# A change to a kernel

A Trainium2 kernel in raw Bass. Each change is traced through the code before it is run; then its result is given, and at the end why.

## The inputs

From the reference program:

~~~python
D_MODEL = 1024
BATCH = 1
SEQ = 512
DEPTH = 2
N_MEM = 256
NORM_EPS = 1e-6
NEG_INF = -1e30
ATTN_BLOCK = 128
LRU_WIDTH = 1024
LRU_BLOCKS = 16
LRU_BLOCK_DIM = LRU_WIDTH // LRU_BLOCKS
CONV_WIDTH = 4
LRU_C = 8.0
LRU_A_MIN = 0.9
LRU_A_MAX = 0.999
DIL_GROUPS = ((128, 1), (512, 4), (2048, 16))
DIL_HEADS = 4
DIL_HEAD_DIM = 128
DIL_WIDTH = DIL_HEADS * DIL_HEAD_DIM
DIL_QKV = len(DIL_GROUPS) * DIL_WIDTH
MEM_HEADS = 4
MEM_HEAD_DIM = 64
MEM_WIDTH = MEM_HEADS * MEM_HEAD_DIM
NSA_HEADS = 16
NSA_KV_GROUPS = 2
NSA_HEADS_PER_GROUP = NSA_HEADS // NSA_KV_GROUPS
NSA_HEAD_DIM = 64
NSA_WIDTH = NSA_HEADS * NSA_HEAD_DIM
NSA_KV = NSA_KV_GROUPS * NSA_HEAD_DIM
CMP_BLOCK = 32
CMP_STRIDE = 16
SLC_BLOCK = 64
SLC_TOP_N = 8
WIN_SIZE = 512
PHI_HIDDEN = 256
SEL_FORCE = 1e6
N_EVEN = (DEPTH + 1) // 2
N_ODD = DEPTH // 2
HAWK_IN_SPLITS = (LRU_WIDTH, LRU_WIDTH, DIL_QKV, DIL_QKV, DIL_QKV, DIL_WIDTH, MEM_WIDTH, MEM_WIDTH)
HAWK_IN = sum(HAWK_IN_SPLITS)
MEM_LEN = 256
def setup_inputs(seed=0):
    out = dict(first_inputs(seed))
    for name, value in second_inputs(seed + 1).items():
        if name != "x":
            out[name + "_2"] = value
    return out
def setup_inputs(seed=0):
    import zlib
    import numpy as np
    out = dict(_drawn_inputs(seed))
    spreads = {}
    factors = {'hawk_norm': 5.693,
     'hawk_gate_a_b': 8.0,
     'hawk_gate_x_b': 8.0,
     'hawk_mem_norm': 8.0,
     'nsa_norm': 7.273,
     'nsa_pe_k': 8.0,
     'nsa_pe_v': 2.949,
     'nsa_mem_norm': 8.0,
     'mem_2': 3.609,
     'lambda_q1_2': 4.649,
     'lambda_k1_2': 4.924,
     'lambda_q2_2': 8.0,
     'lambda_k2_2': 6.804,
     'diff_subln_g_2': 38.924,
     'w_mem_kv_2': 3.529,
     'w_br_mem_2': 3.528,
     'router_bias_2': 6.895}
    for name, (base, spread) in spreads.items():
        noise = np.random.default_rng([zlib.crc32(name.encode()), seed]).standard_normal(out[name].shape)
        drawn = base * np.exp(spread * noise) if base else spread * noise
        out[name] = __import__('jax').numpy.asarray(drawn.astype(out[name].dtype))
    for name, factor in factors.items():
        out[name] = (out[name] * factor).astype(out[name].dtype)
    return out
~~~

## The kernel

This version passes the check below. Parts that the changes do not touch are left out, as marked.

~~~python
import itertools
from collections import namedtuple
from contextlib import ExitStack, contextmanager
import concourse.bass as bass
import numpy as np
from concourse import mybir
F32 = mybir.dt.float32
F32R = mybir.dt.float32r
I32 = mybir.dt.int32
ALU = mybir.AluOpType
ACT = mybir.ActivationFunctionType
AX_X = mybir.AxisListType.X
P = 128
BANK = 512
SEQ = 512
TT = SEQ // P
D = 1024
DK = D // P
N_MEM = 256
MT = N_MEM // P
BIG = 1e30
LRU = 1024
CONV_W = 4
HAWK_COLS = dict(xa=0, za=1024, q=2048, k=3584, v=5120, zb=6656, qm=7168, zm=7424)
DIL_GROUPS, DIL_HEADS, DIL_HD = 3, 4, 128
MEM_HEADS, MEM_HD = 4, 64
# ... lines 27 to 29 left out
NSA_HEADS, NSA_GROUPS, NSA_HD = 16, 2, 64
# ... lines 31 to 33 left out
NSA_OUT = 1280
# ... lines 35 to 38 left out
N_EXPERTS, N_EGROUPS, PER_GROUP, D_FF = 16, 4, 4, 512
# ... lines 40 to 46 left out
def bag(**values):
    return namedtuple("Names", list(values))(**values)
class Chip:
    ps = ident = columns = w_slots = rotate = col = fetched = n_fetched = None
@contextmanager
def stage(nc, *names):
    sems, every, number = {}, [], next(stages)
    for name in names:
        base, _, n = name.partition("*")
# ... lines 56 to 58 left out
    with nc.Block() as block:
        yield block, bag(**sems)
# ... lines 61 to 64 left out
def Tensors(nc):
    with ExitStack() as stack:
        def make(name, shape, dtype=F32):
            t = stack.enter_context(nc.sbuf_tensor(f"{name}_{next(tensors_made)}", shape, dtype))
            places[t.name] = (nc, nc.sbuf_base - 4 * int(np.prod(shape[1:])))
            return t
        yield make
def flat(ap):
    return ap.rearrange("p a b -> p (a b)")
def one(t, index, parts=slice(0, P)):
    return t[parts, bass.ds(index, 1), :].rearrange("p a b -> p (a b)")
def pairs(eng, n, first=0):
# ... lines 77 to 92 left out
    return bag(hi=sb(f"{name}_hi", [P, k, n]), lo=sb(f"{name}_lo", [P, k, n]))
# ... lines 94 to 97 left out
def split(dve, hi, lo, rounded, at, done):
    dve.tensor_copy(as_r(hi), lo).then_inc(rounded, 1)
    dve.wait_ge(rounded, at)
    dve.tensor_tensor(as_r(lo), lo, as_r(hi).bitcast(F32), ALU.subtract).then_inc(done, 1)
def weight_part(m, slot):
    w = m.w_slots[slot]
    return w[:, 0:4, :], w[:, 4:8, :]
def rows_of(w, k0, ks, col, n):
    return w[k0 * P:(k0 + ks) * P, col:col + n].rearrange("(k p) n -> p k n", p=P)
def fetch_ahead(nc, m, pieces):
    with stage(nc) as (block, s):
        @block.sync
        def _(sp):
            for slot, src in enumerate(pieces):
                sp.dma_start(weight_part(m, slot)[1][:, 0:src.shape[1], 0:src.shape[2]], src).then_inc(m.fetched, 16)
    m.n_fetched += len(pieces)
def take_fetched(sp, m, loaded):
    sp.wait_ge(m.fetched, 16 * m.n_fetched)
# ... lines 116 to 127 stand in the diff
        low = job.get("low")
        return low is not None and (job["kind"] != "M" or low[j] is not None)
# ... lines 130 to 142 stand in the diff
        job = plan[n].job
        x, (hi, lo) = job.get("x", xT), weight_part(m, slot)
        bank = (4 * (n % 2) + j) * BANK
        kind, col, w, first_col, toks_of = job["kind"], j * P, job["width"], 0, [j]
        if kind == "M":
            kind, col, w = job["parts"][j]
            first_col, toks_of = col, range(TT)
        for at, t in enumerate(toks_of if kind == "N" else [0]):
            for k in range(4):
                row = 4 * slot + k
                if kind == "T":
                    ntok = job.get("ntok", SEQ)
                    cols = slice(col, col + P)
                    mm = three_passes(pe, ps[:, bank:bank + ntok], (hi[:, k, cols], lo[:, k, cols]),
                                      (x.hi[:, row, 0:ntok], x.lo[:, row, 0:ntok]), row == 0, row == DK - 1)
                else:
                    toks, cols = slice(t * P, (t + 1) * P), slice(first_col, first_col + w)
                    mm = three_passes(pe, ps[:, bank + at * w:bank + (at + 1) * w], (x.hi[:, row, toks], x.lo[:, row, toks]),
                                      (hi[:, k, cols], lo[:, k, cols]), row == 0 and at == 0,
# ... lines 162 to 193 stand in the diff
                for j in range(per):
                    work = angles.turned[:, (turn + j) % 2, :]
                    dve.wait_ge(s.rotated, turn + j + 1)
                    if turn + j >= 2:
                        dve.wait_ge(s.lo_taken, turn + j - 1)
                    dve.tensor_tensor(work, bank_of(n, j), angles.sin[:, :], ALU.mult).then_inc(s.crossed, 1)
                    dve.wait_ge(s.crossed, turn + j + 1)
                    dve.wait_ge(s.straight, turn + j + 1)
                    dve.tensor_tensor(work, raw[:, 4 * c + j, :], work, ALU.add).then_inc(s.summed, 1)
                    if j:
                        low_of_turned(raw, hi, scale, c, j - 1, turn)
                low_of_turned(raw, hi, scale, c, per - 1, turn)
            def low_of_turned(raw, hi, scale, c, j, turn):
                dve.wait_ge(s.hi_taken, turn + j + 1)
# ... lines 208 to 225 stand in the diff
                if n:
                    take_turned(n - 1)
# ... lines 228 to 243 stand in the diff
                        before = plan[n - 1]
                        for i in range(before.per):
                            pe.wait_ge(s.tile_taken, before.tile + i + 1)
# ... lines 247 to 278 stand in the diff
    return lambda act, bank, c, j: act.activation(
        dst[:, j, c * width:(c + 1) * width], bank, func)
def memory_kv(memT, w_kv, n_cols, KT, V):
    return [
        dict(w=w_kv, col=0, chunks=1, width=n_cols, kind="T", take=take_T(KT), x=memT, ntok=N_MEM),
        dict(w=w_kv, col=n_cols, chunks=1, width=n_cols, kind="N", take=take_N(V, width=n_cols), x=memT, ntok=N_MEM),
    ]
def to_columns(nc, m, src, tiles, dst, gain=None, pair=None):
    n = src.shape[2] // P
    width = tiles * P
    with stage(nc, "turned", "taken", "split") as (block, s):
        @block.tensor
        def _(pe):
            for k in range(n):
                if k >= 8:
                    pe.wait_ge(s.split if pair else s.taken, k - 7)
# ... lines 295 to 299 left out
        def _(act):
            for k in range(n):
                act.wait_ge(s.turned, k + 1)
                bank = m.ps[:, (k % 8) * BANK:(k % 8) * BANK + width]
                to = as_r(pair.hi[:, k, 0:width]) if pair else dst[k][:, 0:width]
                scale = 1.0 if gain is None else gain[:, k:k + 1]
                act.activation(to, bank, ACT.Copy, scale=scale).then_inc(s.taken, 1)
        if pair:
            @block.vector
            def _(dve):
                for k in range(n):
                    dve.wait_ge(s.taken, k + 1)
                    bank = m.ps[:, (k % 8) * BANK:(k % 8) * BANK + width]
                    dve.scalar_tensor_tensor(out=as_r(pair.lo[:, k, 0:width]), in0=bank,
                                             scalar=1.0 if gain is None else gain[:, k:k + 1],
                                             in1=as_r(pair.hi[:, k, 0:width]).bitcast(F32), op0=ALU.mult, op1=ALU.subtract).then_inc(s.split, 1)
# ... lines 316 to 322 left out
def rms_rows(nc, m, src, tiles, dst, eps):
    with Tensors(nc) as sb, stage(nc, "summed", "shifted", "rooted", "inverted") as (block, s):
# ... lines 325 to 329 left out
        def _(act):
            for t in range(tiles):
                act.activation(dst[:, t, :], src[:, t, :], ACT.Square, accum_out=sums[:, t:t + 1]).then_inc(s.summed, 1)
            act.wait_ge(s.shifted, 1)
            act.activation(root[:, 0:tiles], var[:, 0:tiles], ACT.Sqrt).then_inc(s.rooted, 1)
        @block.vector
        def _(dve):
            dve.wait_ge(s.summed, tiles)
            dve.tensor_scalar(var[:, 0:tiles], sums[:, 0:tiles], 1.0 / D, eps, ALU.mult, ALU.add).then_inc(s.shifted, 1)
            dve.wait_ge(s.rooted, 1)
            dve.reciprocal(inv[:, 0:tiles], root[:, 0:tiles]).then_inc(s.inverted, 1)
# ... lines 341 to 344 left out
def layer_norm_rows(nc, m, x, gain, shift):
    with Tensors(nc) as sb, stage(nc, "row_loaded", "totalled", "averaged", "centred", "squared", "shifted",
# ... lines 347 to 359 left out
        def _(sp):
            sp.dma_start(g[:, :], gain.partition_broadcast(P)).then_inc(s.row_loaded, 16)
            sp.dma_start(b[:, :], shift.partition_broadcast(P)).then_inc(s.row_loaded, 16)
        @block.scalar
        def _(act):
# ... lines 365 to 371 left out
            act.activation(root[:, :], var[:, :], ACT.Sqrt).then_inc(s.rooted, 1)
# ... lines 373 to 398 left out
def output_product(nc, m, yT, w, x, rescale=1.0, ahead=False):
    K = len(yT)
    steps = [(n, k0, ks) for n in range(2) for k0, ks in pieces_of(K)]
    per_half = len(steps) // 2
    with Tensors(nc) as sb, stage(nc, "weights_loaded*2", "rounded", "y_split", "weights_split", "read") as (block, s):
        hi = sb("y_hi", [P, K, SEQ])
# ... lines 405 to 429 left out
        def _(dve):
            done = 0
            def add(n):
                for t in range(TT):
                    dve.wait_ge(s.read, TT * ((n + 1) * per_half - 1) + t + 1)
                    cols = x[:, t, n * 512:(n + 1) * 512]
# ... lines 436 to 453 left out
    return bag(pieces=running(len(u["pieces"]) for u in units),
               chunks=running(len(u["chunks"]) for u in units),
               dve_copies=running(sum(c["by"] == "dve" for c in u["chunks"]) for u in units),
               act_copies=running(sum(c["by"] == "act" for c in u["chunks"]) for u in units),
               products=running(u.get("products") is not None for u in units),
               closed=running(u["closes"] for u in units),
               scaled=running(len(u["pieces"]) if u["scales"] else 0 for u in units),
               mixed=running(len(u["pieces"]) if u["mixes"] else 0 for u in units))
def piece(mms, at, n, col, stat=0, parts=1, ready=None):
    return bag(mms=mms, at=at, n=n, col=col, stat=stat, parts=parts, ready=ready)
def unit(kind, pieces, chunks, closes=True, scales=True, mixes=False, **more):
    return dict(more, kind=kind, pieces=pieces, chunks=chunks, closes=closes, scales=scales, mixes=mixes)
def column_attention(nc, m, units, n_sets, lag, n_buf, n_slots, mode, tables=None, finish_by="dve", minus_lam=None,
                     zero_rows=(), zeros=None):
    ps = m.ps
# ... lines 469 to 472 left out
    width = 1280
# ... lines 474 to 476 left out
    with Tensors(nc) as sb, stage(nc, "scores_ready", "scanned", "spread_found", "exp_done", "factors_done", "weighed", "scaled",
# ... lines 478 to 480 left out
        for _ in range(n_buf + 2 - 6):
# ... lines 482 to 513 left out
        def _(sp):
            for rows in zero_rows:
                sp.dma_start(rows.rearrange("(b p) d -> p b d", p=P),
                             zeros[:, :].unsqueeze(1).broadcast_to([P, MAX_BLOCKS, D])).then_inc(s.cleared, 16)
            if zero_rows:
                sp.wait_ge(s.cleared, 16 * len(zero_rows))
# ... lines 520 to 650 left out
                        dve.tensor_copy(key_place(k, c), ps[:, c["at"]:c["at"] + c["n"]]).then_inc(s.copied_dve, 1)
# ... lines 652 to 667 left out
        def _(act):
            def exponent(k):
                u = units[k]
                slot = k % n_slots
                if u["kind"] == "plain":
                    wait_room(act, k)
                for n, p in enumerate(u["pieces"]):
# ... lines 675 to 680 left out
                    else:
                        for i in range(p.parts):
                            at = p.stat + i
                            ins = act.activation(part(p, e(k, p), i), part(p, score_ap(p), i), ACT.Exp,
                                                 bias=ntop[:, slot, at:at + 1], accum_out=total[:, slot, at:at + 1])
# ... lines 686 to 710 left out
        def _(pool):
            def build(head):
                if head >= 2:
                    pool.wait_ge(s.scanned, tables["free"](head, cnt))
                tables["build"](pool, head).then_inc(s.tabled, 1)
            def build_quad(q):
                if q >= 2:
                    pool.wait_ge(s.scanned, tables["free_quad"](q, cnt))
                quads(pool, q).then_inc(s.quad_tabled, 1)
            def scale(k):
                u = units[k]
                w = wt[:, k % n_slots, :]
                for n, p in enumerate(u["pieces"]):
                    if u["kind"] == "cmp":
                        blocks = e(k, p).rearrange("p (a n) -> p a n", n=32)
# ... lines 726 to 753 left out
def causal_chunks(base, first="dve", second="dve", third="act"):
    def turns(j):
# ... lines 756 to 768 left out
def memory_columns(nc, m, heads, hd, score_mms, value_of, finish):
    per = P // hd
    units = []
    for h in range(heads):
        base = 1024 * (h % 2)
        units.append(unit(
# ... lines 775 to 777 left out
            [dict(by="dve" if j else "act", at=2048 + j * 512, n=512, dst=j * 512,
                  turns=[(t * N_MEM + j * P, 2048 + j * 512 + t * P) for t in range(TT)]) for j in range(MT)],
# ... lines 780 to 782 left out
    column_attention(nc, m, units, 2, 2, 3, 3, "alone")
def gated_by(yT, first=0):
    return lambda dve, bank, n: dve.tensor_tensor(yT[:, first + n, :], bank, yT[:, first + n, :], ALU.mult)
def memory_jobs(qms, kms, vm, w_kv, memT, qm_job):
    qms_, kms_ = stack_halves(qms, 2, MEM_HD ** -0.5), twice_halves(kms, 2)
    return [
        dict(w=w_kv, col=0, chunks=1, width=256, kind="T", take=kms_.hi, low=kms_.low, x=memT, ntok=N_MEM),
        dict(w=w_kv, col=256, chunks=1, width=256, kind="N", x=memT, ntok=N_MEM,
             take=lambda act, bank, c, j: act.activation(
                 vm[:, j, :, :].rearrange("p a (b d) -> p a b d", d=64)[:, :, 0:3:2, :],
                 bank.rearrange("p (a b d) -> p a b d", a=2, b=2), ACT.Copy)),
        dict(qm_job, take=qms_.hi, low=qms_.low),
    ]
def memory_heads_64(nc, m, qms, kms, vm, yT, first):
# ... lines 797 to 864 stand in the diff
                    else:
# ... lines 866 to 900 stand in the diff
        lruT = sb("lru_T", [P, DK, SEQ])
        w = a["hawk_w_in"][0]
        def job(name, chunks, width, kind, take, skip=0):
            return dict(w=w, col=HAWK_COLS[name] + skip, chunks=chunks, width=width, kind=kind, take=take)
        fetch_ahead(nc, m, job_pieces(job("xa", 2, 512, "T", None)))
        with Tensors(nc) as sb1:
            rows = sb1("rows", [P, TT, D])
            rms_rows(nc, m, x, TT, rows, NORM_EPS)
            to_columns(nc, m, rows, TT, None, m.col["hawk_norm"], xT)
        restT = sb("rest_T", [P, DIL_HEADS + 2, SEQ])
        with Tensors(nc) as sb1:
            xa = sb1("xa", [P, DK, 3 + SEQ])
            qms = sb1("qm_stack", [P, MEM_HEADS, SEQ])
            kms = sb1("km_twice", [P, MEM_HEADS, 2, N_MEM])
            vm = sb1("vm", [P, MT, MEM_HEADS // 2, 192])
# ... lines 916 to 929 stand in the diff
            qT = sb1("qT", [P, 12, SEQ])
            kT = sb1("kT", [P, 12, SEQ])
            v = sb1("v", [P, TT, 1536])
            projection(nc, m, xT, [
                job("q", 3, 512, "T", take_T(qT, scale=DIL_HD ** -0.5)),
                job("k", 3, 512, "T", take_T(kT)),
                job("v", 3, 512, "N", take_N(v)),
            ], ahead=True)
            dilated(nc, m, a, qT, kT, v, restT)
        fetch_ahead(nc, m, output_pieces(a["hawk_w_out"][0]))
        yT = [lruT[:, k, :] for k in range(DK)] + [restT[:, k, :] for k in range(DIL_HEADS + 2)]
        output_product(nc, m, yT, a["hawk_w_out"][0], x, ahead=True)
COLUMN_VECTORS = [
    ("hawk_norm", DK), ("hawk_conv_w", CONV_W * DK), ("hawk_conv_b", DK), ("hawk_gate_a_b", DK), ("hawk_gate_x_b", DK),
# ... lines 944 to 946 left out
def load_columns(nc, m, a):
    with Tensors(nc) as sb, stage(nc, "zeroed", "loaded", "turned") as (block, s):
        rows = sb("vector_rows", [P, 2, P])
        places, at = [], 0
# ... lines 951 to 957 left out
        def _(dve):
            dve.memset(rows[:, :, :], 0.0).then_inc(s.zeroed, 1)
            dve.wait_ge(s.turned, 2)
            dve.tensor_copy(m.columns[:, :], m.ps[:, 0:2 * P])
        @block.sync
        def _(sp):
            sp.wait_ge(s.zeroed, 1)
# ... lines 965 to 970 left out
        def _(pe):
            pe.wait_ge(s.loaded, 16 * len(places))
            for g in range(2):
                pe.transpose(m.ps[:, g * P:(g + 1) * P], rows[:, g, :], m.ident[:, :]).then_inc(s.turned, 1)
def normed_memory(nc, m, mem, gain, memT, room=None, blank=()):
# ... lines 976 to 980 left out
            def _(sp):
                sp.dma_start(rows[:, :, :], mem.rearrange("(t p) d -> p t d", p=P)).then_inc(s.loaded, 16)
                sp.wait_ge(s.loaded, 16)
            @block.gpsimd
            def _(pool):
                for t in blank:
                    pool.memset(t[:, :, :, :], 0.0)
# ... lines 988 to 993 left out
NEAR_COL = (0, 128, 384, 640)
NEAR_ORDER = ((1, 2), (2, 2), (3, 4), (0, 4))
def near_chunks(base):
    return [dict(by="dve", at=base, n=512, dst=0,
                 turns=[(NEAR_COL[0], base), (NEAR_COL[1], base + P), (NEAR_COL[1] + P, base + 2 * P), (NEAR_COL[2], base + 3 * P)]),
            dict(by="act", at=base + 512, n=384, dst=512,
                 turns=[(NEAR_COL[2] + P, base + 512), (NEAR_COL[3], base + 512 + P), (NEAR_COL[3] + P, base + 512 + 2 * P)])]
# ... lines 1001 to 1007 left out
        at = (0, 256, 256 + SEQ, 256 + 2 * SEQ)
        with stage(nc, "loaded") as (block, s):
            @block.sync
            def _(sp):
                for g, name in enumerate(("dist_near", "dist_by4", "dist_by16")):
                    sp.dma_start(dist[:, at[g]:at[g + 1]], a[name]).then_inc(s.loaded, 16)
                sp.wait_ge(s.loaded, 48)
# ... lines 1015 to 1043 left out
def take_halves(dst, shift):
    def take(act, bank):
        for g in range(NSA_GROUPS):
            for h in range(2):
                n = SEQ - shift * h
                ins = act.activation(dst[64 * h:64 * h + 64, g, 0:n], bank[64 * g:64 * g + 64, shift * h:SEQ], ACT.Copy)
        return ins
    return take
def take_all(dst, func=ACT.Copy):
# ... lines 1053 to 1055 left out
def compress(nc, m, a, kc, vc, k_cmp, v_cmp):
    n_pos = CMP_BLOCK // 2
    n_col = SEQ // CMP_STRIDE + 1
    with Tensors(nc) as sb, stage(nc, "w1_loaded*2", "w2_loaded", "zeroed", "embedded", "offset", "hidden_ready",
# ... lines 1060 to 1065 left out
        N = NSA_GROUPS * N_CMP
# ... lines 1067 to 1120 left out
        def _(act):
            for n in range(4):
                act.wait_ge(s.offset, n + 1)
                blocks = m.ps[:, (4 + n) * BANK:(4 + n) * BANK + NSA_GROUPS * n_col].rearrange("p (g n) -> p g n", n=n_col)
                act.activation(hid[:, n, :].rearrange("p (g n) -> p g n", n=N_CMP), blocks[:, :, 0:N_CMP], ACT.Silu,
                               bias=off[:, n:n + 1]).then_inc(s.hidden, 1)
def stack_halves(dst, per, scale=1.0):
# ... lines 1128 to 1138 left out
    return bag(hi=hi, low=low)
def twice_halves(dst, per=1):
# ... lines 1141 to 1153 left out
    return bag(hi=hi, low=low)
# ... lines 1155 to 1163 left out
    def job(name, chunks, width, kind, take):
        return dict(w=w, col=NSA_COLS[name], chunks=chunks, width=width, kind=kind, take=take)
    with Tensors(nc) as sb:
        yT = sb("nsa_yT", [P, NSA_OUT // P, SEQ])
# ... lines 1168 to 1216 left out
            def _(sp):
                sp.dma_start(causal[:, :], a["dist_causal"]).then_inc(s.loaded, 16)
                sp.dma_start(cmp_tab[:, :, :], a["dist_cmp"]).then_inc(s.loaded, 16)
                sp.dma_start(sees_any[:, :], a["sees_any"]).then_inc(s.loaded, 16)
                sp.wait_ge(s.loaded, 48)
            @block.gpsimd
            def _(pool):
                pool.memset(zeros[:, :], 0.0)
            @block.vector
            def _(dve):
                dve.wait_ge(s.loaded, 48)
                g = gates[:, 0, 0:3 * NSA_HEADS:3]
                dve.tensor_scalar(g, g, sees_any[:, 0:1], None, ALU.mult)
# ... lines 1230 to 1274 left out
        turns = sb("turns", [P, SEQ])
        @block.sync
        def _(sp):
            sp.dma_start(pos[:, :], a["positions_2"].partition_broadcast(P)).then_inc(s.loaded, 16)
            sp.dma_start(freq[:, :], a["rope_freq"]).then_inc(s.loaded, 16)
# ... lines 1280 to 1305 left out
        def _(act):
            act.wait_ge(s.reduced, 1)
            act.activation(sin[:, :], sin[:, :], ACT.Sin)
            act.activation(cos[:, :], cos[:, :], ACT.Sin)
# ... lines 1310 to 1317 left out
        def _(sp):
            for i, name in enumerate(("q1", "q2", "k1", "k2")):
                sp.dma_start(v[:, i, :], a[f"lambda_{name}_2"][layer:layer + 1, :].partition_broadcast(P)).then_inc(s.loaded, 16)
# ... lines 1321 to 1331 left out
        def _(act):
            act.wait_ge(s.step, 2)
            act.activation(ex[:, :], dots[:, :], ACT.Exp).then_inc(s.exped, 1)
# ... lines 1335 to 1339 left out
            def _(sp):
                sp.dma_start(mask[:, :], a["mask_causal"]).then_inc(s.loaded, 16)
                sp.wait_ge(s.loaded, 16)
# ... lines 1343 to 1368 left out
        def _(pool):
            pool.memset(ones[:, :], 1.0)
            for h in range(0, DA_HEADS, 2):
                pool.tensor_tensor(sq[:, h, :], y[:, h, :], y[:, h, :], ALU.mult).then_inc(s.squared, 1)
# ... lines 1373 to 1414 left out
    K = CONV2 // P
# ... lines 1416 to 1435 left out
    steps = [(n, b) for n in range(2) for b in range(3)]
# ... lines 1437 to 1439 left out
        K = branches[b][2]
# ... lines 1441 to 1448 left out
        for _, _, K in branches:
# ... lines 1450 to 1524 left out
def route(nc, m, a, xT, x, moe):
    G, E = N_EGROUPS, PER_GROUP
# ... lines 1527 to 1529 left out
        bias = sb("bias", [P, N_EXPERTS])
# ... lines 1531 to 1533 left out
        gm, gsel, hit, first, second, inside = (sb(n, [P, TT, 4]) for n in (
            "group_top", "group_sel", "hit", "first", "second", "inside"))
# ... lines 1536 to 1540 left out
        slot = sb("slot", [P, TT, 2])
        cnt, nblk, end = (sb(n, [P, N_EXPERTS]) for n in ("count", "blocks", "block_end"))
        number = sb("block_number", [P, MAX_BLOCKS])
        before = sb("before", [P, P])
# ... lines 1545 to 1548 left out
        def _(sp):
            sp.dma_start(w[:, :, :], a["w_router_2"].rearrange("(k p) n -> p k n", p=P)).then_inc(s.loaded, 16)
            sp.dma_start(bias[:, :], a["router_bias_2"].rearrange("(a n) -> a n", a=1).partition_broadcast(P)).then_inc(s.loaded, 16)
            sp.dma_start(number[:, :], a["block_number"].partition_broadcast(P)).then_inc(s.loaded, 16)
            sp.dma_start(before[:, :], a["before"]).then_inc(s.loaded, 16)
# ... lines 1554 to 1571 left out
        def _(act):
            act.wait_ge(s.centred, 1)
            act.activation(flat(sc[:, :, :]), flat(lg[:, :, :]), ACT.Exp).then_inc(s.exped, 1)
# ... lines 1575 to 1791 left out
        def _(pool):
            for n in range(2 * TT):
                pool.indirect_dma_start(out=rows[:, n, :], out_offset=None, in_=moe.y_rows,
                                        in_offset=bass.IndirectOffsetOnAxis(ap=moe.slot[:, n:n + 1], axis=0)).then_inc(s.fetched[n], 16)
# ... lines 1796 to 1810 left out
    def job(name, chunks, width, kind, take):
        return dict(w=w, col=IN2[name], chunks=chunks, width=width, kind=kind, take=take)
    with Tensors(nc) as sb:
        xT = columns_pair(sb, "x_cols", DK, SEQ)
# ... lines 1815 to 1868 left out
            def _(sp):
                sp.dma_start(g[:, :], a["final_norm"].rearrange("(a n) -> a n", a=1).partition_broadcast(P)).then_inc(m.fetched, 16)
# ... lines 1871 to 1874 left out
            def _(dve):
                dve.wait_ge(m.fetched, 16 * m.n_fetched)
                for t in range(TT):
                    dve.tensor_tensor(x[:, t, :], normed[:, t, :], g[:, :], ALU.mult)
# ... lines 1879 to 1908 left out
def program(nc, a, out):
    with Tensors(nc) as sb, nc.psum_tensor("ps", [P, 8 * BANK], F32) as ps:
        m = Chip()
        m.ps, m.col = ps, {}
# ... lines 1913 to 1919 left out
            def _(sp):
                sp.dma_start(m.ident[:, :], a["ident"]).then_inc(s.loaded, 16)
                sp.dma_start(x[:, :, :], a["x"][0].rearrange("(t p) d -> p t d", p=P)).then_inc(s.loaded, 16)
                sp.wait_ge(s.loaded, 32)
# ... lines 1924 to 1934 left out
        memT = columns_pair(sb, "mem2_T", DK, N_MEM)
        with stage(nc, "loaded") as (block, s):
            @block.sync
            def _(sp):
                sp.dma_start(m.rotate[:, :], a["rotate"]).then_inc(s.loaded, 16)
                sp.wait_ge(s.loaded, 16)
# ... lines 1941 to 1946 left out
            def _(sp):
                sp.dma_start(out[0].rearrange("(t p) d -> p t d", p=P), x[:, :, :]).then_inc(s.stored, 16)
                sp.wait_ge(s.stored, 16)
# ... lines 1950 to 1962 left out
~~~

## The check

Each version is built for the chip and then run in the instruction-level simulator with its race detector on. The run must end, and the outputs must be finite and agree with the reference within bounds. A version can fail by a data race, a semaphore race, a deadlock, NaN or inf, wrong values, a read of memory that it has not written, or a refusal by the build. The simulator fills memory that was never written with NaN and refuses most reads of bytes that still belong to an earlier tile.

## Change 1, to the kernel above

~~~diff
--- before.py
+++ after.py
@@ -116,12 +116,13 @@
     sp.sem_inc(loaded, 16)
 def job_pieces(job):
     return [rows_of(job["w"], 4 * slot, 4, job["col"], job["width"]) for slot in range(2)]
-def projection(nc, m, xT, jobs, ahead=False, beside=None, angles=None):
+def projection(nc, m, xT, jobs, ahead=False, beside=None, angles=None, rider=None):
     ps = m.ps
-    Chunk = namedtuple("Chunk", "job c per tile low turn")
-    plan, tiles, lows, turns = [], 0, 0, 0
+    Chunk = namedtuple("Chunk", "job c per tile low turn wn read")
+    plan, tiles, lows, turns, weighted, read = [], 0, 0, 0, 0, 0
+    rider = rider or bag(names=(), dve={}, act={}, act_first=None, pool=None, sync=None)
     def tiles_of(job):
-        if job["kind"] == "M":
+        if job["kind"] in "MG":
             return len(job["parts"])
         return job["width"] // P if job["kind"] == "T" else job.get("ntok", SEQ) // P
     def has_low(job, j):
@@ -130,13 +131,15 @@
     for job in jobs:
         for c in range(job["chunks"]):
             per = tiles_of(job)
-            plan.append(Chunk(job, c, per, tiles, lows, turns))
+            plan.append(Chunk(job, c, per, tiles, lows, turns, weighted, read))
             tiles += per
+            if job["kind"] != "G":
+                weighted, read = weighted + 1, tiles
             turns += per if job.get("turn") else 0
             lows += sum(has_low(job, j) for j in range(per))
     def bank_of(n, j):
         job = plan[n].job
-        cols = BANK if job["kind"] == "M" else job.get("ntok", SEQ) if job["kind"] == "T" else job["width"]
+        cols = BANK if job["kind"] in "MG" else job.get("ntok", SEQ) if job["kind"] == "T" else job["width"]
         at = (4 * (n % 2) + j) * BANK
         return ps[:, at:at + cols]
     def products(pe, n, j, slot):
@@ -162,32 +165,36 @@
                                       row == DK - 1 and at == len(toks_of) - 1)
         return mm
     with stage(nc, "weights_loaded*2", "rounded", "weights_split*2", "slot_read", "tile_ready", "tile_taken",
-               "tile_split", "rotated", "straight", "crossed", "summed", "hi_taken", "lo_taken", "beside") as (block, s):
+               "tile_split", "rotated", "straight", "crossed", "summed", "hi_taken", "lo_taken", "beside", *rider.names) as (block, s):
         @block.sync
         def _(sp):
-            for n, (job, c, per, tile, low, turn) in enumerate(plan):
+            for n, (job, c, per, tile, low, turn, wn, read) in enumerate(plan):
+                if job["kind"] == "G":
+                    continue
                 w = job["width"]
                 for slot in range(2):
                     if ahead and n == 0:
                         take_fetched(sp, m, s.weights_loaded[slot])
                         continue
-                    if n and slot == 0:
-                        sp.wait_ge(s.slot_read, n)
-                    elif n:
-                        sp.wait_ge(s.tile_ready, tile)
+                    if wn and slot == 0:
+                        sp.wait_ge(s.slot_read, wn)
+                    elif wn:
+                        sp.wait_ge(s.tile_ready, read)
                     sp.dma_start(weight_part(m, slot)[1][:, :, 0:w], rows_of(job["w"], 4 * slot, 4, job["col"] + c * w, w)).then_inc(
                         s.weights_loaded[slot], 16)
+                if n == 0 and rider.sync:
+                    rider.sync(sp, s)
         @block.vector
         def _(dve):
             def take_low(n):
-                job, c, per, tile, low, turn = plan[n]
+                job, c, per, tile, low, turn, wn, read = plan[n]
                 for j in range(per):
                     if has_low(job, j):
                         dve.wait_ge(s.tile_taken, tile + j + 1)
                         low_of = job["low"][j] if job["kind"] == "M" else job["low"]
                         low_of(dve, bank_of(n, j), c, j).then_inc(s.tile_split, 1)
             def take_turned(n):
-                job, c, per, tile, low, turn = plan[n]
+                job, c, per, tile, low, turn, wn, read = plan[n]
                 if not job.get("turn"):
                     return
                 raw, hi, scale = job["turn"]
@@ -208,18 +215,21 @@
                 dve.scalar_tensor_tensor(out=as_r(raw[:, 4 * c + j, :]), in0=angles.turned[:, (turn + j) % 2, :], scalar=scale,
                                          in1=as_r(hi[:, 4 * c + j, :]).bitcast(F32), op0=ALU.mult, op1=ALU.subtract).then_inc(s.lo_taken, 1)
             work = beside[1](dve, s.beside) if beside else iter(())
-            for n, (job, c, per, tile, low, turn) in enumerate(plan):
+            for n, (job, c, per, tile, low, turn, wn, read) in enumerate(plan):
                 w = job["width"]
                 if beside and n >= beside[0]:
                     dve.wait_ge(s.tile_taken, plan[n - 1].tile)
                 for slot in range(2):
                     if slot and n:
                         take_low(n - 1)
-                    dve.wait_ge(s.weights_loaded[slot], 16 * n + 16)
-                    hi, lo = weight_part(m, slot)
-                    for k in (0, 2):
-                        split(dve, hi[:, k:k + 2, 0:w], lo[:, k:k + 2, 0:w], s.rounded,
-                              4 * n + (2 * slot + k // 2 + 1), s.weights_split[slot])
+                    if job["kind"] != "G":
+                        dve.wait_ge(s.weights_loaded[slot], 16 * wn + 16)
+                        hi, lo = weight_part(m, slot)
+                        for k in (0, 2):
+                            split(dve, hi[:, k:k + 2, 0:w], lo[:, k:k + 2, 0:w], s.rounded,
+                                  4 * wn + (2 * slot + k // 2 + 1), s.weights_split[slot])
+                    if (n, slot) in rider.dve:
+                        rider.dve[n, slot](dve, s)
                     if beside and n >= beside[0]:
                         next(work, None)
                         next(work, None)
@@ -228,16 +238,23 @@
             take_low(len(plan) - 1)
             for _ in work:
                 pass
+            if "last" in rider.dve:
+                rider.dve["last"](dve, s)
         @block.tensor
         def _(pe):
-            for n, (job, c, per, tile, low, turn) in enumerate(plan):
+            for n, (job, c, per, tile, low, turn, wn, read) in enumerate(plan):
                 if n >= 2:
                     pe.wait_ge(s.tile_taken, plan[n - 1].tile)
                     if plan[n - 1].low:
                         pe.wait_ge(s.tile_split, plan[n - 1].low)
                     if plan[n - 1].turn:
                         pe.wait_ge(s.crossed, plan[n - 1].turn)
-                pe.wait_ge(s.weights_split[0], 2 * n + 2)
+                if job["kind"] == "G":
+                    job["ready"](pe, s)
+                    for j in range(per):
+                        job["product"](pe, bank_of(n, j), j).then_inc(s.tile_ready, 1)
+                    continue
+                pe.wait_ge(s.weights_split[0], 2 * wn + 2)
                 for j in range(per):
                     mm = products(pe, n, j, 0)
                     if j == 0 and n and plan[n - 1].job.get("turn"):
@@ -247,32 +264,40 @@
                             pe.matmul(bank_of(n - 1, i), m.rotate[:, :], before.job["turn"].raw[:, 4 * before.c + i, :],
                                       start=True, stop=True).then_inc(s.rotated, 1)
                 mm.then_inc(s.slot_read, 1)
-                pe.wait_ge(s.weights_split[1], 2 * n + 2)
+                pe.wait_ge(s.weights_split[1], 2 * wn + 2)
                 for j in range(per):
                     products(pe, n, j, 1).then_inc(s.tile_ready, 1)
         @block.scalar
         def _(act):
             def take_turned(n):
-                job, c, per, tile, low, turn = plan[n]
+                job, c, per, tile, low, turn, wn, read = plan[n]
                 if job.get("turn"):
                     for j in range(per):
                         act.wait_ge(s.summed, turn + j + 1)
                         act.activation(as_r(job["turn"].hi[:, 4 * c + j, :]), angles.turned[:, (turn + j) % 2, :], ACT.Copy,
                                        scale=job["turn"].scale).then_inc(s.hi_taken, 1)
-            for n, (job, c, per, tile, low, turn) in enumerate(plan):
+            if rider.act_first:
+                rider.act_first(act, s)
+            for n, (job, c, per, tile, low, turn, wn, read) in enumerate(plan):
                 if n:
                     take_turned(n - 1)
+                if job["kind"] == "G":
+                    job["before"](act, s)
                 for j in range(per):
                     act.wait_ge(s.tile_ready, tile + j + 1)
                     job["take"](act, bank_of(n, j), c, j).then_inc(s.tile_taken, 1)
+                if n in rider.act:
+                    rider.act[n](act, s)
         @block.gpsimd
         def _(pool):
-            for n, (job, c, per, tile, low, turn) in enumerate(plan):
+            for n, (job, c, per, tile, low, turn, wn, read) in enumerate(plan):
                 if job.get("turn"):
                     for j in range(per):
                         raw = job["turn"].raw[:, 4 * c + j, :]
                         pool.wait_ge(s.rotated, turn + j + 1)
                         pool.tensor_tensor(raw, raw, angles.cos[:, :], ALU.mult).then_inc(s.straight, 1)
+            if rider.pool:
+                rider.pool(pool, s)
 def take_T(dst, func=ACT.Copy, first=0, per=4, scale=1.0):
     return lambda act, bank, c, j: act.activation(dst[:, per * c + (first + j), :], bank, func, scale=scale)
 def take_N(dst, func=ACT.Copy, width=512):
@@ -797,68 +822,43 @@
     memory_columns(nc, m, MEM_HEADS, MEM_HD,
                    lambda out, h, t: stacked_scores(out, qms[:, h, t * P:(t + 1) * P], kms[:, h, :, :]),
                    lambda h, j: vm[:, j, h // 2, 64 * (h % 2):64 * (h % 2) + P], gated_by(yT, first))
-def lru(nc, m, a, xa, yT):
+def lru_rider(sb, m, a, xa, yT, steps):
     K = LRU // P
-    with Tensors(nc) as sb, stage(nc, "zeroed", "blocks_loaded", "padded", "conv", "gates_ready",
-                                  "rate", "soft", "s_ready", "root_ready", "step", "banks") as (block, s):
-        cw = m.col["hawk_conv_w"].rearrange("p (j k) -> p j k", k=K)
-        cb, gab, gxb, lam = (m.col[f"hawk_{n}"] for n in ("conv_b", "gate_a_b", "gate_x_b", "lambda"))
-        sp_ = sb("softplus", [P, 6, K])
-        blocks = [sb("blocks_a", [P, K, P]), sb("blocks_x", [P, K, P])]
-        xc = sb("xc", [P, K, SEQ])
-        gi = sb("gi", [P, K, SEQ])
-        r1 = sb("r1", [P, K, SEQ])
-        @block.sync
-        def _(sp):
-            sp.wait_ge(s.zeroed, 2)
-            for blk, name in zip(blocks, ("hawk_gate_a_w", "hawk_gate_x_w")):
-                for b in range(2):
-                    sp.dma_start(blk[64 * b:64 * b + 64, :, 64 * b:64 * b + 64],
-                                 a[name][0].rearrange("(k b) i j -> b i k j", b=2)[b]).then_inc(s.blocks_loaded, 16)
-        @block.gpsimd
-        def _(pool):
-            for blk in blocks:
-                pool.memset(blk[:, :, :], 0.0).then_inc(s.zeroed, 1)
-        @block.tensor
-        def _(pe):
-            pe.wait_ge(s.blocks_loaded, 64)
-            pe.wait_ge(s.conv, K * CONV_W)
-            for c in range(K):
-                for g in range(2):
-                    n = 2 * c + g
-                    if n >= 8:
-                        pe.wait_ge(s.banks, n - 7)
-                    pe.matmul(m.ps[:, (n % 8) * BANK:(n % 8 + 1) * BANK], blocks[g][:, c, :], xc[:, c, :],
-                              start=True, stop=True).then_inc(s.gates_ready, 1)
-        @block.scalar
-        def _(act):
-            act.activation(sp_[:, 0, :], lam[:, :], ACT.Abs).then_inc(s.soft, 1)
-            act.wait_ge(s.soft, 1)
-            act.activation(sp_[:, 1, :], sp_[:, 0, :], ACT.Exp, scale=-1.0).then_inc(s.soft, 1)
-            act.wait_ge(s.soft, 2)
-            act.activation(sp_[:, 2, :], sp_[:, 1, :], ACT.Ln, bias=1.0).then_inc(s.soft, 1)
-            act.activation(sp_[:, 3, :], lam[:, :], ACT.Relu, scale=-1.0).then_inc(s.soft, 1)
-            for c in range(K):
-                for g, (dst, bias) in enumerate(((r1, gab), (gi, gxb))):
-                    n = 2 * c + g
-                    act.wait_ge(s.gates_ready, n + 1)
-                    act.activation(dst[:, c, :], m.ps[:, (n % 8) * BANK:(n % 8 + 1) * BANK], ACT.Sigmoid,
-                                   bias=bias[:, c:c + 1]).then_inc(s.banks, 1)
-            act.wait_ge(s.rate, 1)
-            act.wait_ge(s.banks, 2 * K)
-            for c in range(K):
-                act.activation(r1[:, c, :], r1[:, c, :], ACT.Tanh, scale=sp_[:, 5, c:c + 1]).then_inc(s.s_ready, 1)
-            act.wait_ge(s.s_ready, K)
-            act.wait_ge(s.step, 2)
-            act.activation(xa[:, :, 0:SEQ], r1[:, :, :], ACT.Sqrt).then_inc(s.root_ready, 1)
-        @block.vector
-        def _(dve):
-            dve.memset(xa[:, :, 0:3], 0.0).then_inc(s.padded, 1)
-            dve.wait_ge(s.padded, 1)
+    cw = m.col["hawk_conv_w"].rearrange("p (j k) -> p j k", k=K)
+    cb, gab, gxb, lam = (m.col[f"hawk_{n}"] for n in ("conv_b", "gate_a_b", "gate_x_b", "lambda"))
+    soft = sb("softplus", [P, 6, K])
+    blocks = [sb("blocks_a", [P, K, P]), sb("blocks_x", [P, K, P])]
+    xc = sb("xc", [P, K, SEQ])
+    gi = sb("gi", [P, 4, SEQ])
+    rate = sb("rate", [P, 4, SEQ])
+    def sync(sp, s):
+        sp.wait_ge(s.zeroed, 2)
+        for blk, name in zip(blocks, ("hawk_gate_a_w", "hawk_gate_x_w")):
+            for b in range(2):
+                sp.dma_start(blk[64 * b:64 * b + 64, :, 64 * b:64 * b + 64],
+                             a[name][0].rearrange("(k b) i j -> b i k j", b=2)[b]).then_inc(s.blocks_loaded, 16)
+    def act_first(act, s):
+        act.activation(soft[:, 0, :], lam[:, :], ACT.Abs).then_inc(s.soft, 1)
+        act.wait_ge(s.soft, 1)
+        act.activation(soft[:, 1, :], soft[:, 0, :], ACT.Exp, scale=-1.0).then_inc(s.soft, 1)
+        act.wait_ge(s.soft, 2)
+        act.activation(soft[:, 2, :], soft[:, 1, :], ACT.Ln, bias=1.0).then_inc(s.soft, 1)
+        act.activation(soft[:, 3, :], lam[:, :], ACT.Relu, scale=-1.0).then_inc(s.soft, 1)
+    def rates(dve, s):
+        dve.memset(xa[:, :, 0:3], 0.0).then_inc(s.padded, 1)
+        dve.wait_ge(s.soft, 4)
+        dve.tensor_tensor(soft[:, 4, :], soft[:, 2, :], soft[:, 3, :], ALU.add).then_inc(s.rated, 1)
+        dve.wait_ge(s.rated, 1)
+        dve.tensor_scalar(soft[:, 5, :], soft[:, 4, :], -8.0, None, ALU.mult).then_inc(s.rated, 1)
+        dve.tensor_scalar(soft[:, 4, :], soft[:, 4, :], 4.0, None, ALU.mult).then_inc(s.rated, 1)
+        dve.wait_ge(s.padded, 1)
+    def conv(p):
+        def run(dve, s):
+            dve.wait_ge(s.tile_taken, 2 * p + 2)
             for j in range(CONV_W):
                 if j:
-                    dve.wait_ge(s.conv, K * j)
-                for c in range(K):
+                    dve.wait_ge(s.conv, 8 * p + 2 * j)
+                for c in (2 * p, 2 * p + 1):
                     x = xa[:, c, j:j + SEQ]
                     if j == 0:
                         ins = dve.tensor_scalar(xc[:, c, :], x, cw[:, 0, c:c + 1], cb[:, c:c + 1], ALU.mult, ALU.add)
@@ -866,35 +866,71 @@
                         ins = dve.scalar_tensor_tensor(out=xc[:, c, :], in0=x, scalar=cw[:, j, c:c + 1], in1=xc[:, c, :],
                                                        op0=ALU.mult, op1=ALU.add)
                     ins.then_inc(s.conv, 1)
-            dve.wait_ge(s.soft, 4)
-            dve.tensor_tensor(sp_[:, 4, :], sp_[:, 2, :], sp_[:, 3, :], ALU.add).then_inc(s.padded, 1)
-            dve.wait_ge(s.padded, 2)
-            dve.tensor_scalar(sp_[:, 5, :], sp_[:, 4, :], 4.0, None, ALU.mult).then_inc(s.rate, 1)
-            dve.wait_ge(s.banks, 2 * K)
-            dve.wait_ge(s.conv, K * CONV_W)
-            dve.tensor_tensor(flat(gi[:, :, :]), flat(gi[:, :, :]), flat(xc[:, :, :]), ALU.mult).then_inc(s.step, 1)
-            dve.wait_ge(s.step, 1)
-            dve.wait_ge(s.s_ready, K)
-            dve.tensor_scalar(flat(xc[:, :, :]), flat(r1[:, :, :]), 1.0, None, ALU.add).then_inc(s.step, 1)
-            dve.wait_ge(s.step, 2)
-            dve.reciprocal(flat(xc[:, :, :]), flat(xc[:, :, :])).then_inc(s.step, 1)
-            dve.wait_ge(s.step, 3)
-            dve.wait_ge(s.root_ready, 1)
-            dve.scalar_tensor_tensor(out=xa[:, :, 0:SEQ], in0=xa[:, :, 0:SEQ], scalar=2.0, in1=xc[:, :, :],
-                                     op0=ALU.mult, op1=ALU.mult).then_inc(s.step, 1)
-            dve.wait_ge(s.step, 4)
-            dve.memset(xa[:, :, 0:1], 1.0).then_inc(s.step, 1)
-            dve.wait_ge(s.step, 5)
-            dve.tensor_tensor(gi[:, :, :], gi[:, :, :], xa[:, :, 0:SEQ], ALU.mult).then_inc(s.step, 1)
-            dve.tensor_scalar(flat(r1[:, :, :]), flat(r1[:, :, :]), -1.0, 1.0, ALU.mult, ALU.add).then_inc(s.step, 1)
-            dve.wait_ge(s.step, 7)
-            dve.tensor_tensor(flat(r1[:, :, :]), flat(r1[:, :, :]), flat(xc[:, :, :]), ALU.mult).then_inc(s.step, 1)
-            dve.wait_ge(s.step, 8)
-            for c in range(K):
-                dve.tensor_tensor_scan(xc[:, c, :], r1[:, c, :], gi[:, c, :], 0.0, ALU.mult, ALU.add).then_inc(s.step, 1)
-            for c in range(K):
-                dve.wait_ge(s.step, 9 + c)
-                dve.tensor_tensor(yT[:, c, :], yT[:, c, :], xc[:, c, :], ALU.mult)
+        return run
+    def set_of(p):
+        return slice(2 * (p % 2), 2 * (p % 2) + 2)
+    def gate_job(p):
+        def ready(pe, s):
+            if p == 0:
+                pe.wait_ge(s.blocks_loaded, 64)
+            pe.wait_ge(s.conv, 8 * p + 8)
+        def product(pe, bank, j):
+            c = 2 * p + j // 2
+            return pe.matmul(bank, blocks[j % 2][:, c, :], xc[:, c, :], start=True, stop=True)
+        def before(act, s):
+            if p >= 2:
+                act.wait_ge(s.scanned, 2 * p - 2)
+        def take(act, bank, c, j):
+            c = 2 * p + j // 2
+            dst, bias = ((rate, gab), (gi, gxb))[j % 2]
+            return act.activation(dst[:, 2 * (p % 2) + j // 2, :], bank, ACT.Sigmoid, bias=bias[:, c:c + 1])
+        return dict(kind="G", chunks=1, width=BANK, parts=range(4), ready=ready, product=product, before=before, take=take)
+    def decay(p):
+        def run(act, s):
+            pair = slice(2 * p, 2 * p + 2)
+            act.wait_ge(s.tile_taken, steps.taken[p])
+            if p == 0:
+                act.wait_ge(s.rated, 3)
+            for c in (2 * p, 2 * p + 1):
+                act.activation(xa[:, c, 0:SEQ], rate[:, 2 * (p % 2) + c % 2, :], ACT.Tanh, scale=soft[:, 4, c:c + 1]).then_inc(s.tanh, 1)
+            act.wait_ge(s.tanh, 2 * p + 2)
+            for c in (2 * p, 2 * p + 1):
+                at = 2 * (p % 2) + c % 2
+                act.activation(rate[:, at, :], rate[:, at, :], ACT.Exp, scale=soft[:, 5, c:c + 1]).then_inc(s.decayed, 1)
+            act.activation(xa[:, pair, 0:SEQ], xa[:, pair, 0:SEQ], ACT.Sqrt).then_inc(s.decayed, 1)
+        return run
+    def scan(p):
+        def run(dve, s):
+            pair, at = slice(2 * p, 2 * p + 2), set_of(p)
+            dve.wait_ge(s.decayed, 3 * p + 3)
+            dve.scalar_tensor_tensor(out=xa[:, pair, 0:SEQ], in0=rate[:, at, :], scalar=1.0, in1=xa[:, pair, 0:SEQ],
+                                     op0=ALU.add, op1=ALU.mult).then_inc(s.step, 1)
+            dve.wait_ge(s.step, 3 * p + 1)
+            dve.memset(xa[:, pair, 0:1], 1.0).then_inc(s.step, 1)
+            dve.wait_ge(s.step, 3 * p + 2)
+            dve.wait_ge(s.driven, p + 1)
+            dve.tensor_tensor(gi[:, at, :], gi[:, at, :], xa[:, pair, 0:SEQ], ALU.mult).then_inc(s.step, 1)
+            dve.wait_ge(s.step, 3 * p + 3)
+            for c in (2 * p, 2 * p + 1):
+                i = 2 * (p % 2) + c % 2
+                dve.tensor_tensor_scan(xc[:, c, :], rate[:, i, :], gi[:, i, :], 0.0, ALU.mult, ALU.add).then_inc(s.scanned, 1)
+        return run
+    def pool(eng, s):
+        for blk in blocks:
+            eng.memset(blk[:, :, :], 0.0).then_inc(s.zeroed, 1)
+        for p in range(5):
+            if p:
+                eng.wait_ge(s.scanned, 2 * p)
+                pair = slice(2 * p - 2, 2 * p)
+                eng.tensor_tensor(yT[:, pair, :], yT[:, pair, :], xc[:, pair, :], ALU.mult)
+            if p < 4:
+                eng.wait_ge(s.tile_taken, steps.taken[p])
+                eng.wait_ge(s.conv, 8 * p + 8)
+                eng.tensor_tensor(gi[:, set_of(p), :], gi[:, set_of(p), :], xc[:, 2 * p:2 * p + 2, :], ALU.mult).then_inc(s.driven, 1)
+    return bag(
+        names=("zeroed", "blocks_loaded", "soft", "padded", "rated", "conv", "tanh", "decayed", "driven", "step", "scanned"),
+        dve={(0, 1): rates, **{at: conv(p) for p, at in enumerate(steps.conv)}, **{at: scan(p) for p, at in enumerate(steps.scan)}},
+        act={n: decay(p) for p, n in enumerate(steps.gates)}, act_first=act_first, pool=pool, sync=sync), gate_job
 def hawk_layer(nc, m, a, x):
     with Tensors(nc) as sb:
         xT = columns_pair(sb, "hawk_xT", DK, SEQ)
@@ -916,14 +952,17 @@
             with Tensors(nc) as sb2:
                 memT = columns_pair(sb2, "memT", DK, N_MEM)
                 normed_memory(nc, m, a["mem"][0], m.col["hawk_mem_norm"], memT, [w_[:, 0:4, :] for w_ in m.w_slots], [vm])
+                rider, gates = lru_rider(sb2, m, a, xa, lruT, bag(
+                    conv=((1, 1), (2, 0), (2, 1), (4, 0)), gates=(3, 5, 7, 10), scan=((6, 1), (8, 1), (11, 1), "last"),
+                    taken=(16, 24, 32, 40)))
+                mem_k, mem_v, mem_q = memory_jobs(qms, kms, vm, a["hawk_w_mem_kv"][0], memT, job("qm", 1, 256, "T", None))
                 projection(nc, m, xT, [
                     job("xa", 2, 512, "T", lambda act, bank, c, j: act.activation(xa[:, 4 * c + j, 3:3 + SEQ], bank, ACT.Copy)),
-                ] + memory_jobs(qms, kms, vm, a["hawk_w_mem_kv"][0], memT, job("qm", 1, 256, "T", None)) + [
-                    job("za", 2, 512, "T", take_T(lruT, ACT.Silu)),
-                    job("zb", 1, 512, "T", take_T(restT, ACT.Silu)),
+                    job("za", 1, 512, "T", take_T(lruT, ACT.Silu)), gates(0),
+                    job("za", 1, 512, "T", take_T(lruT, ACT.Silu, first=4), 512), gates(1),
+                    job("zb", 1, 512, "T", take_T(restT, ACT.Silu)), gates(2), mem_k, mem_v, gates(3), mem_q,
                     job("zm", 1, 256, "T", take_T(restT, ACT.Silu, first=4, per=2)),
-                ], ahead=True)
-            lru(nc, m, a, xa, lruT)
+                ], ahead=True, rider=rider)
             memory_heads_64(nc, m, qms, kms, vm, restT, 4)
         fetch_ahead(nc, m, job_pieces(job("q", 3, 512, "T", None)))
         with Tensors(nc) as sb1:
~~~

### Trace

**Step 1. The hunks in order.**
- `projection` gains `rider`, kind "G", and Chunk fields `wn` (weighted chunks before) and `read` (tile count up to the last weighted chunk).
- Sync skips G, waits on `wn`/`read`, and runs `rider.sync` after chunk 0.
- Vector: splits are guarded, and hooks sit at (n, slot) and "last".
- Tensor: G branch with `ready` and `product`. Scalar: `act_first`, `before`, `rider.act`. Gpsimd: `rider.pool`.
- `lru` becomes `lru_rider`: buffers softplus, two blocks, xc, half-size gi and rate, and 11 semaphores.
- `hawk_layer` reorders the jobs, places the rider inside sb2 and drops `lru`.

**Step 2. The plan.** The chunks as n: job, first tile, wn, read:
- 0 xa 0,0,0; 1 xa 4,1,4; 2 za 8,2,8; 3 G0 12,3,12
- 4 za 16,3,12; 5 G1 20,4,20; 6 zb 24,4,20; 7 G2 28,5,28
- 8 mem_k 32,5,28; 9 mem_v 34,6,34; 10 G3 36,7,36
- 11 mem_q 40,7,36; 12 zm 42,8,42; end 44.

`taken=(16, 24, 32, 40)` equals the tile counts after G0 to G3. `gates=(3, 5, 7, 10)` are the G indices. The second za job passes skip 512 and `first=4`, so it writes lruT 4 to 7.

**Step 3. Are weight slots overwritten while still read?** Slot 0 of n=4 waits `slot_read` 3, met by PE chunks 0, 1, 2. Slot 1 waits `tile_ready` 12, which is chunk 2's last slot-1 product. For n=11 the waits are 7 (chunks 0, 1, 2, 4, 6, 8, 9) and 36, the end of mem_v. For n=12 they are 8 and 42. The vector engine waits `16 * wn + 16` and rounds to `4 * wn + ...`; the PE waits `2 * wn + 2`. Every counter advances only on weighted chunks, so the numbers meet.

**Step 4. PSUM reuse.** G0 uses banks 4 to 7 and waits `tile_taken` 8, so chunk 1 is evacuated. n=4 uses banks 0 to 3 and waits 12, so chunk 2 is evacuated. G3 (banks 0 to 3, after mem_k) waits 34 and `tile_split` 2; `take_low(8)` runs at (9, 1). n=12 waits 40 and lows 2, both met. Each gate matmul writes one full 512-column bank with start and stop. The Trainium skill demands bank separation between engines; these waits give it.

**Step 5. Softplus and the convolution.** `act_first` gives `soft` 4 with waits between dependent rows. `rates` waits for it, writes row 4, waits `rated` 1, writes row 5 = -8·row 4, then multiplies row 4 by 4 in place. Is the last pair hazardous, since the later instruction overwrites what the earlier one reads? It is a write after a read on one queue. The VectorE page warns of stale same-engine reads after writes; here the earlier op has likely consumed its input before the later one writes. Only a detector stricter than that would complain; it stays the open doubt.

conv(0) at (1, 1) waits `tile_taken` 2, conv(1) 4, conv(2) at (2, 1) 6, conv(3) at (4, 0) 8: channel c is tile c. Taps wait `8 * p + 2 * j`; for p=2, j=3 that is 22, all earlier groups plus three taps of two. The three padding columns are awaited through `padded`, and ACT's evacuation of the xa tiles writes only from column 3.

**Step 6. Gate tiles.** `ready` waits 64 on four block DMAs (4×16), issued after `zeroed` 2 from the two Pool memsets, and conv 8, 16, 24, 32. Tiles j=0..3 give channels 2p, 2p, 2p+1, 2p+1 with blocks a, x, a, x, matching `take` into rate and gi. p=2 reuses set 0 after `scanned` 2; p=3 reuses set 1 after 4. Each is the last reader of that set, and Pool's gi product precedes it through `driven`.

**Step 7. `decay` against earlier readers of xa.** Tanh writes xa[:, c, 0:512], which conv read at shifts 0 to 3. The PE waited conv 8p+8 before the gate tiles, and ACT waited on those tiles; `act.wait_ge(s.tile_taken, steps.taken[p])` also orders rate. `rated` 3 covers both scales. Exp overwrites rate in place after `tanh` 2p+2, and Sqrt uses the same wait. Three `decayed` increments per pair match `3 * p + 3`.

**Step 8. `scan` and Pool.** Steps 3p+1, 3p+2 and 3p+3 match three increments per pair. The scan overwrites xc: the PE's read ended before the gate tiles ACT took, and Pool's read ended before `driven` p+1. Pool then multiplies yT by xc after `scanned` 2p. The yT channels are ready: for p=1, tiles through 16 are taken, covering chunk 2; for p=3 the pair 4:6 comes from chunk 4, ending at tile 20, and 32 was already awaited. The last trip, p=4, waits 8 and skips the second half.

**Step 9. Can the engines wait in a ring?**
- Vector at (6, 1) has issued chunk 6's splits, then needs `decayed` 3 (ACT after n=3) and `driven` 1 (tile_taken 16, conv 8). Of the vector engine, chunks 2 and 3 need only earlier work.
- At (8, 1) it needs decayed 6 from n=5, and driven 2, which Pool reaches after scanned 2.
- ACT at n=7 needs scanned 2, given at (6, 1); at n=10 it needs 4, given at (8, 1).
- At (11, 1) it needs decayed 9 from n=7 and driven 3 after scanned 4.
- "last" needs 12 and driven 4, given after tile_taken 40 and scanned 6.

Each wait looks only backward, so no ring forms.

**Step 10. Values.** With u = 4·softplus·r, a = exp(-2u), and (1+a)·sqrt(tanh u) = sqrt(1-a²), since tanh u = (1-a)/(1+a). That equals the old 2·sqrt(t)/(1+t). Column 0 becomes 1 as before. No sign makes Sqrt's input negative.

**Step 11. Space and operands.** The old `lru` held 192 + 8192 + 3×16384 = 57,536 bytes with memT already freed. The new sb2 holds memT 16,384 + 192 + 8192 + 16,384 + 8192 + 8192 = 57,536, the same peak at the same depth. `normed_memory` ends before the rider allocates. In the rider, Pool touches only SBUF, and the vector inputs all start at partition 0. The stage holds 16 + 11 semaphores with no repeated names.

**Step 12. Weighing.** No failing line emerges. The riskiest new access is `decay` overwriting xa beneath the convolution, closed by `pe.wait_ge(s.conv, 8 * p + 8)` followed by the gate tiles. The remaining doubt is the in-place scaling of softplus row 4 directly after a read of it. The forecast is a pass.

Verdict before the run: it passes the check (chance of passing: 85 in 100).

### Result

The version passed the check. It also gave the right result on a Trainium2 chip.

## Why change 1 passed

A near version failed with a data race:

~~~text
RaceCondition: Single-core race (core 0)
WRITE(rate_34) without proper synchronization with prior op READ(rate_34) which is DVE instruction #114, but this WRITE is only synchronized with DVE instructions through #110.
Prior Instruction I-661 : DVE TensorScalarPtr wait:S[step_8_0]>=3 out=[dt.float32@xc_32_set:[[4096, 128], [1, 512]]] in=[dt.float32@rate_34_set:[[2048, 128], [1, 512]], 0, dt.float32@gi_33_set:[[2048, 128], [1, 512]]] op0=AluOpType.mult reverse0=False op1=AluOpType.add reverse1=False apply_transpose=False is_tensor_scalar_addr=False is_scalar_tensor_tensor=True is_tensor_tensor_scan=True negate_second_output=False  update:S[scanned_8_0]++1
[cut]
~~~

From that version to this one:

~~~diff
--- before.py
+++ after.py
@@ -282,4 +282,6 @@
                 if n:
                     take_turned(n - 1)
+                if job["kind"] == "G":
+                    job["before"](act, s)
                 for j in range(per):
                     act.wait_ge(s.tile_ready, tile + j + 1)
@@ -876,9 +878,12 @@
             c = 2 * p + j // 2
             return pe.matmul(bank, blocks[j % 2][:, c, :], xc[:, c, :], start=True, stop=True)
+        def before(act, s):
+            if p >= 2:
+                act.wait_ge(s.scanned, 2 * p - 2)
         def take(act, bank, c, j):
             c = 2 * p + j // 2
             dst, bias = ((rate, gab), (gi, gxb))[j % 2]
             return act.activation(dst[:, 2 * (p % 2) + j // 2, :], bank, ACT.Sigmoid, bias=bias[:, c:c + 1])
-        return dict(kind="G", chunks=1, width=BANK, parts=range(4), ready=ready, product=product, take=take)
+        return dict(kind="G", chunks=1, width=BANK, parts=range(4), ready=ready, product=product, before=before, take=take)
     def decay(p):
         def run(act, s):
~~~

The place most easily broken is the reuse of half-size buffers. `rate = sb("rate", [P, 4, SEQ])` holds two pairs, so gate chunk n=7 (p=2) writes places 0 and 1 again, which `scan(0)` reads at hook (6, 1). The line that keeps it right is `act.wait_ge(s.scanned, 2 * p - 2)` in `before`, called by `job["before"](act, s)` ahead of the chunk's evacuation: 2 for p=2, 4 for p=3.

The near version lacks exactly these lines. Its message names a READ of rate by a `TensorScalarPtr` waiting `step` >= 3 and incrementing `scanned`, so the first scan of p=0. The unsynchronised WRITE is likely the Sigmoid of n=7 into place 0.

Its other waits reach only chunk 6's last split, through the tensor engine's `s.weights_split[1]` wait. The three `step` instructions of `scan(0)` follow that split, and then the first scan; this fits #110 and #114. `ready` asks only for `conv` 24, reached by `conv(2)` at (2, 1), before that scan is issued.

The rule, from the message, is that a write needs a wait covering the earlier read on another engine. `before` adds that, and no ring, since `scanned` 2 and 4 come from (6, 1) and (8, 1).

The trace in hindsight. The forecast was right. Step 6 decided it: "p=2 reuses set 0 after `scanned` 2; p=3 reuses set 1 after 4" is the pair of waits that the near version lacks, and step 9 showed that they close no ring. One sentence of step 3 is too wide: "Every counter advances only on weighted chunks" does not hold for `tile_ready`, which each G product also increments; the sync waits on it are right because `read` holds the tile count through the last weighted chunk, with the G tiles before it included. Step 12 ranked the overwrite of xa beneath the convolution as riskiest; the near run instead exposed the reuse of rate, which step 6 had already closed. Step 5's open doubt was about scaling softplus row 4 in place after a read on the same queue: the race detector did not report this pair, and the chip run gave the right result.

To carry over. When a pipelined rewrite shrinks a buffer to two alternating sets, check that the writer of pair p waits for the last reader of pair p-2 on every engine, and that this reader is issued early enough for the wait to be met.
